# A change to a kernel

A Trainium2 kernel in raw Bass. Each change is traced through the code before it is run; then its result is given, and at the end why.

## The inputs

From the reference program:

~~~python
D_MODEL = 1024
BATCH = 1
SEQ = 512
DEPTH = 2
MLA_HEADS = 8
MLA_NOPE = 64
MLA_ROPE = 32
MLA_V = 64
Q_LORA = 384
KV_LORA = 256
MLA_WIDTH = MLA_HEADS * MLA_V
DIL_PAIRS = ((128, 1), (512, 4), (2048, 16))
DIL_GROUPS = 3
DIL_HEADS = 8
DIL_HD = 64
DIL_WIDTH = DIL_HEADS * DIL_HD
ROT_DIM = DIL_HD // 4
MIX_WIDTH = MLA_WIDTH + DIL_WIDTH
ROPE_THETA = 500000.0
Q_BLOCK = 128
EPS = 1e-6
IN_SPLITS = (Q_LORA, KV_LORA, MLA_ROPE, MLA_WIDTH, 3 * DIL_GROUPS * DIL_WIDTH, DIL_WIDTH)
IN_WIDTH = Q_LORA + KV_LORA + MLA_ROPE + MLA_WIDTH + 3 * DIL_GROUPS * DIL_WIDTH + DIL_WIDTH
DEPTH_2 = 1
CHUNK = 64
N_HEADS = 16
N_KV_HEADS = 4
HEAD_DIM = 64
WINDOW = 128
WINDOW_CHUNKS = WINDOW // CHUNK
N_BUCKETS = 32
MAX_DISTANCE = 128
LRU_WIDTH = D_MODEL
LRU_BLOCKS = 16
LRU_BLOCK = LRU_WIDTH // LRU_BLOCKS
CONV_WIDTH = 4
LRU_C = 8.0
D_FF = 2816
RMS_EPS = 1e-6
Q_W = N_HEADS * HEAD_DIM
KV_W = N_KV_HEADS * HEAD_DIM
IN_W = Q_W + 2 * KV_W + 2 * LRU_WIDTH
N_BRANCHES = 2
def setup_inputs(seed=0):
    out = dict(first_inputs(seed))
    for name, value in second_inputs(seed + 1).items():
        if name != "x":
            out[name + "_2"] = value
    return out
def setup_inputs(seed=0):
    import zlib
    import numpy as np
    out = dict(_drawn_inputs(seed))
    spreads = {}
    factors = {'norm_g': 8.0,
     'q_norm_g': 8.0,
     'kv_norm_g': 8.0,
     'rg_a_b_2': 3.678,
     'attn_sinks_2': 8.0,
     'ffn2_post_g_2': 3.554}
    for name, (base, spread) in spreads.items():
        noise = np.random.default_rng([zlib.crc32(name.encode()), seed]).standard_normal(out[name].shape)
        drawn = base * np.exp(spread * noise) if base else spread * noise
        out[name] = __import__('jax').numpy.asarray(drawn.astype(out[name].dtype))
    for name, factor in factors.items():
        out[name] = (out[name] * factor).astype(out[name].dtype)
    return out
~~~

## The kernel

This version passes the check below. Parts that the changes do not touch are left out, as marked.

~~~python
from contextlib import ExitStack
import numpy as np
import concourse.bass as bass
from concourse import mybir
F32 = mybir.dt.float32
F32R = mybir.dt.float32r
BF16 = mybir.dt.bfloat16
ALU = mybir.AluOpType
ACT = mybir.ActivationFunctionType
AX = mybir.AxisListType
P = 128
S = 512
D = 1024
NT = S // P
# ... lines 15 to 17 left out
NOPE, ROPE, HD = 64, 32, 64
# ... lines 19 to 22 left out
CW = 256
# ... lines 24 to 38 left out
NEG = -1e30
# ... lines 40 to 59 left out
class Plan:
    def __init__(self):
# ... lines 62 to 65 left out
        self.pair = {}
        self.npair = 0
        self.reuse = {}
        self.last = [None, None]
# ... lines 70 to 76 left out
        self.items = []
        self.item_at = {}
        self.groups = []
        self.o_dve = self.o_act = 0
# ... lines 81 to 89 left out
        self.pair[key] = 3
# ... lines 91 to 99 left out
        self.pair[key] = pair
# ... lines 101 to 107 left out
        self.pair[key] = 2 + key[1] % 2
# ... lines 109 to 116 left out
        self.last[p] = key
# ... lines 118 to 122 left out
    def add_chunk(self, key, kt, cols, last):
        self.chunk[key] = len(self.chunks)
        self.chunks.append((key, kt, cols, last))
# ... lines 126 to 151 left out
    def attention(self, name, items, between):
        start = len(self.items)
        for it in items:
            n = len(self.items)
            it.update(n=n, first=it["t"] == 0, last=it["t"] == NT - 1)
            self.items.append(it)
            p = self.pair["item", n] = self.npair % 2
            self.npair += 1
# ... lines 160 to 165 stand in the diff
                it["o_dve"] = self.o_dve = self.o_dve + 1
                if it["kind"] != "mla":
                    self.o_act += 1
                it["o_act"] = self.o_act
            if len(self.items) == start + 2:
                between()
        self.item_at[name] = (start, len(self.items))
# ... lines 173 to 177 left out
def make_plan():
    pl = Plan()
    for k in range(NT):
        pl.aside(("xt", k), "a", 2 + k % 2)
    for L in range(DEPTH):
        pl.split(("x", L), KD)
        pl.norm(("x", L), KD)
        for hh in range(2):
            for w, g in DILATED_ORDER[hh]:
                if w in ("vv", "vw"):
# ... lines 188 to 192 left out
                    continue
                pl.gemm((w, L, hh, g), "d")
                pl.rope[w, L, hh, g] = len(pl.rope) + 1
            pl.attention(("dil", L, hh), [dict(kind="dil", L=L, t=t, j=2 * hh + jj, hh=hh, jj=jj)
                                          for jj in range(2) for t in range(NT)],
# ... lines 198 to 206 left out
        for j in range(4):
            pl.value(("dil", L, j))
# ... lines 209 to 259 left out
    for j in range(4):
        if j == 3:
            pl.event(("mo", 3, "first"))
# ... lines 263 to 283 left out
        pl.by[key] = "x"
        pl.reuse[f, "w2", p] = pl.last[p]
        pl.last[p] = key
# ... lines 287 to 290 left out
def build_program(nc, a, out):
    pl = make_plan()
    ctx = ExitStack()
    with ctx:
# ... lines 295 to 315 left out
        PR = place("PR", [P, 2, 2 * S])
# ... lines 317 to 331 left out
        LSM = place("LSM", [P, HEADS, NT])
        RLM = place("RLM", [P, HEADS, NT])
        RES = place("RES", [P, 2, NT, 2, 4])
        NAT = place("NAT", [P, 2, 2, 2, NT, 4])
# ... lines 336 to 340 left out
        SLS = place("SLS", [P, QH, NT], offset=small_at + 256)
        SEX = place("SEX", [P, QH, NT], offset=small_at + 512)
        SRL = place("SRL", [P, QH, NT], offset=small_at + 768)
        QSP = place("QSP", [P, 8])
        RI = place("RI", [P, 1, S])
        RC = place("RC", [P, 3, NT])
# ... lines 347 to 349 left out
        EPSC = place("EPSC", [P, 1])
# ... lines 351 to 365 left out
        OUN = view(9216, 4, 2, S)
        CATD = place("CATD", [P, 4, 2, S], F32R, offset=arena_at + 4 * 9216)
        GA = view(13312, NT, S)
        VRES = view(13312, NT, CW)
        GB = view(15360, NT, S)
# ... lines 371 to 373 left out
        MASK = place("MASK", [P, 5, 2 * P], BF16, offset=arena_at + 4 * 19456)
# ... lines 375 to 386 left out
        CATM = place("CATM", [P, 4, 2, S], F32R, offset=arena_at)
# ... lines 388 to 416 left out
        OSU = view(8192, KD, S)
# ... lines 418 to 441 left out
        PS = ctx.enter_context(nc.psum_tensor("PS", [P, 8 * S], F32))
        def bank(i, n=1):
            return PS[:, i * S:(i + n) * S]
# ... lines 445 to 491 left out
        nm_ready = sem("nm_ready")
        p_ready = sem("p_ready")
        t_ready = sem("t_ready")
        pt_dve = sem("pt_dve")
        pt_act = sem("pt_act")
        pv_done = sem("pv_done")
        o_dve = sem("o_dve")
        o_act = sem("o_act")
# ... lines 500 to 576 left out
        def cols(w, c0, n=CW):
# ... lines 578 to 620 left out
        def group_slot(t, f, g):
            g = g - SEVEN * FAST0[f]
            first = pl.chunk[f, "w1", 1] % 2
# ... lines 624 to 678 left out
        def by_residue(ap):
            return ap.rearrange("p (r i) -> p r i", r=NT)
# ... lines 681 to 684 left out
        def score_products(it):
# ... lines 686 to 695 left out
            elif it["kind"] == "dil":
                jj = it["jj"]
# ... lines 698 to 788 left out
        def _(sp):
# ... lines 790 to 796 left out
            for x, src in enumerate(chunk_source(pl.chunks[2][0])):
                sp.dma_start(half_of(THIRD, x), src).then_inc(landed[0], 16)
            at_row = VECTORS[0][1]
            n_dma = 0
            for name, n in VECTORS[1:]:
                src = a[name]
                src = src.rearrange("(k p) -> k p", p=P) if len(src.shape) == 1 else (
# ... lines 804 to 806 left out
                while done < n:
                    r = at_row % P
                    m = min(n - done, P - r)
                    sp.dma_start(ROWS[r:r + m, at_row // P, :], src[done:done + m, :]).then_inc(consts_in, 16)
# ... lines 811 to 814 left out
            def load(c, src):
# ... lines 816 to 821 left out
                sp.dma_start(slot(WS, c, kt, n), src).then_inc(landed[c % 2], 16)
# ... lines 823 to 881 left out
        def _(pool):
# ... lines 883 to 886 left out
            pool.dma_start(MASK[:, :, :], a["dil_mask"]).then_inc(tabs_in, 16)
# ... lines 888 to 905 left out
            for L in range(DEPTH):
# ... lines 907 to 922 left out
                pool.wait_ge(pv_done, pl.item_at["dil", L, 1][1])
# ... lines 924 to 933 left out
                pool.wait_ge(cat_lo, pl.val["dil", L, 3])
# ... lines 935 to 958 left out
            def residual(first, old, c):
                for k in range(2, KD):
                    pool.wait_ge(scaled_ready, first + k + 1)
                    nc.gpsimd.tensor_tensor(X[:, k, :], old[:, k, :], SUMMED[k][:, :], ALU.add).then_inc(x_new, 1)
                part = slice(2 * 512, 3 * 512)
                pool.wait_ge(piece_hi, 3 * (first // KD) + 3)
# ... lines 965 to 986 left out
        def _(pe):
# ... lines 988 to 1013 left out
            def feature_major(key, tiles=((0, P), (P, P)), new=None, norm=None, between=None, order=range(KD)):
# ... lines 1015 to 1019 left out
                for step, k in enumerate(order):
# ... lines 1021 to 1024 left out
                    if new and new[0] == "cat":
                        pe.wait_ge(cat_lo, pl.val[("mla" if k < 4 else "dil", new[1], k % 4)])
# ... lines 1027 to 1029 left out
                    if new and new[0] != "cat":
                        last = three_as_split(new, k, parts)
                        continue
# ... lines 1033 to 1035 left out
            def tile_by_tile(key):
# ... lines 1037 to 1040 left out
                for m in range(2):
                    cols_m = slice(m * P, (m + 1) * P)
# ... lines 1043 to 1046 left out
            def token_major(key):
# ... lines 1048 to 1051 left out
                for k in range(KD):
                    for t in range(NT):
                        tok = slice(t * P, (t + 1) * P)
# ... lines 1055 to 1057 left out
            def value_half(w, L, hh, part):
                c = pl.chunk[w, L, hh, part]
                weights(c)
                if part == 0:
# ... lines 1062 to 1065 left out
                    elif hh or L:
                        past = pl.item_at["dil", L, 0][1] if hh else pl.item_at["mla", L - 1][1]
                        results_taken(past)
# ... lines 1069 to 1072 left out
                for k in range(KD // 2):
                    for t in (2, 3, 0, 1):
                        if (w, hh, part, k) == ("vv", 0, 0, 0) and t < 2:
                            pe.wait_ge(*((inv_copied, pl.copied["x", L]) if t == 0 else (small_dve, 2)))
                        tok = slice(t * P, (t + 1) * P)
# ... lines 1078 to 1106 left out
            def norm_spread(name):
                b = bank(norm_bank(name))
                pe.wait_ge(wide_ready, pl.stat[name])
                for t in range(NT):
                    tok = slice(t * P, (t + 1) * P)
                    wide = (rms_columns(name)[:, t:t + 1].broadcast_to([P, P]) if waited_for(name)
                            else norm_tile(name)[:, tok])
                    last = nc.tensor.transpose(b[:, tok], wide, IDN[:, :])
                last.then_inc(inv_ready, 1)
            def results_taken(n):
                by_dve, by_act = results_before(n)
                if by_dve:
# ... lines 1119 to 1124 stand in the diff
                ahead = kind != "mla"
                def scores(n):
                    it = pl.items[n]
                    take_pair(("item", n))
                    if kind == "mla" and n == n0:
                        pe.wait_ge(stack_zero, it["L"] + 1)
                    if kind == "mla" and it["first"]:
# ... lines 1132 to 1134 left out
                    for b, c0, w, q, k, start in score_products(it):
                        acc = bank(2 * pl.pair["item", n] + b)
# ... lines 1137 to 1140 left out
                def turn(n):
                    it = pl.items[n]
                    if n == n0 and kind == "dil":
# ... lines 1144 to 1147 left out
                    for b in range(2):
                        pe.wait_ge(p_ready, 2 * n + 1 + b)
                        for k in blocks_of(it):
                            for r in range(2):
                                last = nc.tensor.transpose(turned_half(bank(4 + r), 4 * b + k),
                                                           PR[rows_of(r), n % 2, b * S + k * P:b * S + (k + 1) * P],
                                                           IDN[rows_of(r), rows_of(r)])
                        last.then_inc(t_ready, 1)
                def spread_sums(n):
                    it = pl.items[n]
# ... lines 1158 to 1160 left out
                        pe.wait_ge(gated_a, g)
                    for t in range(NT):
                        last = nc.tensor.transpose(bank(7)[:, t * P:(t + 1) * P],
                                                   RLB[:, 2 * t:2 * t + 2, :].rearrange("p h d -> p (h d)"), IDN[:, :])
                    last.then_inc(rlt_ready, 1)
                def values(n):
# ... lines 1167 to 1174 stand in the diff
                        elif kind == "dil":
                            pe.wait_ge(dve_out, pl.dve_out[filler_of[name]])
                            pe.wait_ge(w0_in if it["hh"] else v0_in, 16 * 12 * (it["L"] + 1))
                        else:
                            pe.wait_ge(act_out, pl.act_out["uv", it["L"], 1])
                    for dst, k, v, start, stop in value_products(it):
# ... lines 1181 to 1185 left out
                results_taken(n0)
# ... lines 1187 to 1189 left out
                for n in range(n0, n1 - 1):
# ... lines 1191 to 1195 left out
                    if not ahead and n > n0:
                        if pl.items[n - 1]["last"]:
# ... lines 1198 to 1208 left out
            def ffn(f):
                n0 = FAST0[f]
                def rows_turned(k):
# ... lines 1212 to 1215 left out
                    for t in range(NT):
                        tok = slice(t * P, (t + 1) * P)
                        last = nc.tensor.transpose(bank(6 + k % 2)[:, tok], X[:, k, tok], IDN[:, :])
                    last.then_inc(xt_ready, 1)
                def up(i):
                    for b, w in enumerate(("w1", "w3")):
# ... lines 1222 to 1226 left out
                        for k in range(KD):
                            if f == "f2" and i == 1 and b == 0:
                                rows_turned(k)
                            if i == 0 and b == 1:
                                if f == "f2":
                                    norm_between((f, "pre"), k)
                                elif k == 0:
                                    norm_sum(("fin",), KD)
                                    norm_sum((f, "pre"), KD)
                                elif k == 4:
# ... lines 1237 to 1241 left out
                            if i == 0 and b == 0:
                                last = three_as_split((f, "pre"), k, parts)
                                continue
# ... lines 1245 to 1289 left out
                for i in range(FFC):
# ... lines 1291 to 1293 left out
                    order = ([(k, m) for half in (w2_order[:4], w2_order[4:]) for k in range(2) for m in half]
                             if i == 0 else [(k, m) for m in w2_order for k in range(2)])
                    for step, (k, m) in enumerate(order):
# ... lines 1297 to 1303 left out
                        else:
                            t, h = divmod(w2_order.index(m), 2)
                            tok, feats = slice(t * P, (t + 1) * P), slice(h * S, (h + 1) * S)
# ... lines 1307 to 1505 left out
            for key in RECURRENCE_ORDER:
                if key[0] == "gates":
                    recurrence_gates(key[1])
                elif key[0] == "wv":
# ... lines 1510 to 1525 left out
            for j in range(8):
                feature_major(("gate", j), between=rest if j == 0 else None)
                if j < 4:
                    key = ("catb", j)
                    if j == 0:
                        results_taken(pl.item_at["swa",][1])
# ... lines 1532 to 1553 left out
        def _(act):
# ... lines 1555 to 1559 left out
            def hi_of_chunk(c):
# ... lines 1561 to 1565 left out
                if pl.chunks[c][0][0] == "ukv":
                    for k in range(kt):
                        ins = nc.scalar.activation(halves_apart(WH, c, k), halves_together(WS, c, k), ACT.Copy)
                    ins.then_inc(w_hi, 1)
                    return
                if pl.chunks[c][0][0:3:2] == ("in", 2):
                    nc.scalar.activation(last_latents(WH, c), last_latents(WS, c), ACT.Copy).then_inc(w_hi, 1)
                    return
                if pl.chunks[c][0][0] == "uq":
                    for dst, src in zip(query_put(WH, c), query_cut(WS, c)):
                        ins = nc.scalar.activation(dst, src, ACT.Copy)
                    ins.then_inc(w_hi, 1)
                    return
                nc.scalar.activation(WH[:, c % 2, 0:kt * n], staged(c, kt * n), ACT.Copy).then_inc(w_hi, 1)
            def hi_piece(c, i):
# ... lines 1581 to 1583 left out
                part = slice(i * 512, (i + 1) * 512)
                nc.scalar.activation(WH[:, c % 2, part], WS[:, c % 2, part], ACT.Copy
                                     ).then_inc(piece_hi if i < 3 else w_hi, 1)
            def squares(name, src, ks, ready=None):
                for k in ks:
                    if ready:
                        act.wait_ge(*ready(k))
# ... lines 1591 to 1595 left out
                    nc.scalar.activation(SQ[:, (n - 1) % 2, :], src(k), ACT.Square, scale=gain).then_inc(sq_ready, 1)
            def rms(name, width):
                act.wait_ge(sum_ready, pl.stat[name])
                if name == ("f1", "post"):
                    nc.scalar.activation(rms_columns(name), bank(norm_bank(name))[:, 0:NT], ACT.Sqrt, scale=1.0 / width
                                         ).then_inc(std_ready, 1)
                    return
                nc.scalar.activation(rms_columns(name), bank(norm_bank(name))[:, 0:NT], ACT.Sqrt,
                                     bias=EPSC[:, 0:1], scale=1.0 / width).then_inc(std_ready, 1)
            def hi_and_copy(name, k):
# ... lines 1606 to 1608 left out
                nc.scalar.activation(bank(6 + k % 2), X[:, k, :], ACT.Copy, scale=gain_of(name, k)).then_inc(x_up, 1)
            def hi_of_gained(name, k, after):
                act.wait_ge(*after)
                nc.scalar.activation(UH[:, k, :], X[:, k, :], ACT.Copy, scale=gain_of(name, k)).then_inc(hi_done, 1)
            def from_token_major(key, dst, func):
                ready(key)
                acc = pair(key).rearrange("p a (b n) -> p (a b) n", b=2)
                for t in range(NT):
                    ins = nc.scalar.activation(dst[:, t, :], acc[:, t, :], func, scale=RC[:, 2, t:t + 1])
                took(key, ins)
            def copy_inverse(name):
                act.wait_ge(inv_ready, pl.stat[name])
                dst = RI[:, 0, :] if before_products(name) else norm_tile(name)
                nc.scalar.activation(dst, inverse_rms(name), ACT.Copy).then_inc(inv_copied, 1)
# ... lines 1623 to 1627 left out
            def hi_of_products(name, kt, dst):
                for k in range(kt):
                    act.wait_ge(mul_ready, pl.mul[name, k])
                    nc.scalar.activation(dst(k), TMP[:, (pl.mul[name, k] - 1) % 2, :], ACT.Copy
                                         ).then_inc(hi_done, 1)
            def took(key, ins):
                ins.then_inc(act_out, 1)
            def ready(key):
                act.wait_ge(acc_ready, pl.acc[key])
            def exp_of_item(n, heads=(0, 1)):
                it = pl.items[n]
                kind, t, j = it["kind"], it["t"], it["j"]
                for b in heads:
                    act.wait_ge(nm_ready, 2 * n + 1 + b)
                    if n >= 2:
                        act.wait_ge(t_ready, 2 * n - 3 + b)
                    sc = bank(2 * pl.pair["item", n] + b)
                    pr = PR[:, n % 2, b * S:(b + 1) * S]
                    if kind == "mla":
                        h = 2 * j + b
                        last = nc.scalar.activation(pr, sc, ACT.Exp, bias=NMM[:, h, t:t + 1], scale=1.0,
                                                    accum_out=LSM[:, h, t:t + 1])
                    elif kind == "dil":
                        hh, h = it["hh"], 2 * it["jj"] + b
                        nc.scalar.activation(pr[:, 0:2 * P], sc[:, 0:2 * P], ACT.Exp,
                                             bias=NAT[:, hh, 0, 0, t, h:h + 1], scale=-1.0,
                                             accum_out=NAT[:, hh, 1, 0, t, h:h + 1])
                        last = nc.scalar.activation(pr[:, 2 * P:], sc[:, 2 * P:], ACT.Exp,
                                                    bias=RES[:, hh, t, 0, h:h + 1], scale=-1.0,
                                                    accum_out=RES[:, hh, t, 1, h:h + 1])
                    else:
                        w = min(t + 1, 2) * P
                        for u in range(2):
                            h = 4 * j + 2 * u + b
                            last = nc.scalar.activation(pr[:, u * 2 * P:u * 2 * P + w], sc[:, u * 2 * P:u * 2 * P + w],
                                                        ACT.Exp, bias=SNM[:, h, t:t + 1], scale=-1.0,
                                                        accum_out=SLS[:, h, t:t + 1])
                    last.then_inc(p_ready, 1)
            def turned(n):
                act.wait_ge(t_ready, 2 * n + 2)
                if n >= 2:
                    act.wait_ge(pv_done, n - 1)
                it = pl.items[n]
                nc.scalar.activation(used_half(it, PT[:, n % 2, S:]), used_half(it, bank(5)), ACT.Copy
                                     ).then_inc(pt_act, 1)
# ... lines 1673 to 1679 stand in the diff
                    act.wait_ge(o_dve, pl.items[pl.item_at["mla", L][0] + NT * j + NT - 1]["o_dve"])
                    dst, src = CATM[:, j, 0, :], GA[:, j, :]
                else:
                    act.wait_ge(val_ready, NT * L + j + 1)
                    dst, src = CATD[:, j, 0, :], GB[:, j, :]
                nc.scalar.activation(dst, src, ACT.Copy).then_inc(cat_hi, 1)
            def stack_high(h):
                for i in range(2):
                    ins = nc.scalar.activation(QRS[quarter(2 * (h % 2) + i), h // 2 % 2 * 2, :],
                                               QRH[quarter(h % 4), h // 4, :].bitcast(F32), ACT.Copy)
                ins.then_inc(stack_hi, 1)
            def sums_wide(it):
# ... lines 1692 to 1696 left out
                nc.scalar.activation(RLB.rearrange("p (t h) d -> p t h d", h=2),
                                     rl.unsqueeze(3).broadcast_to([P, NT, 2, HD]), ACT.Copy).then_inc(rl_ready, 1)
            def attention(name, filler):
                n0, n1 = pl.item_at[name]
                mla = name[0] == "mla"
                if not mla:
                    table(ACT.Exp)
                exp_of_item(n0)
                exp_of_item(n0 + 1)
                filler()
                for n in range(n0, n1):
                    more = n0 + 1 < n + 1 < n1
                    if more:
                        exp_of_item(n + 1, (0, 1) if mla else (0,))
                    turned(n)
                    if mla and pl.items[n]["last"]:
# ... lines 1713 to 1718 stand in the diff
                        hi_of_value(("mla", name[1], pl.items[n - 2]["j"]))
                if mla:
                    hi_of_value(("mla", name[1], HEADS // 2 - 1))
                else:
                    result(pl.items[n1 - 1])
                act.wait_ge(w_hi, pl.chunk[filler_of[name]] + 3)
            def ffn(f):
# ... lines 1726 to 1732 left out
                def rows_out(k):
                    act.wait_ge(xt_ready, k + 1)
                    nc.scalar.activation(XT[:, :, k * P:(k + 1) * P], bank(6 + k % 2).rearrange("p (t n) -> p t n", t=NT),
                                         ACT.Copy).then_inc(xt_out, 1)
# ... lines 1737 to 1739 left out
                def gained(k):
# ... lines 1741 to 1746 left out
                    nc.scalar.activation(AG[:, k, :], X[:, k, :], ACT.Copy, scale=gain_of((f, "pre"), k)
                                         ).then_inc(gained_ready, 1)
                def sums_hi(x):
# ... lines 1750 to 1753 left out
                    nc.scalar.activation(dst[:, :, :, :], SUMS[:, 2 * x:2 * x + 2], ACT.Copy).then_inc(s_hi, 1)
                def group_hi(i, j):
# ... lines 1756 to 1766 left out
                    nc.scalar.activation(group_slot(WH, f, g), group_source(i, j), ACT.Copy).then_inc(grp_hi, 1)
                def keep(i, x):
# ... lines 1769 to 1777 left out
                    nc.scalar.activation(dst, group_bank(f, x), ACT.Copy).then_inc(p_kept, 1)
# ... lines 1779 to 1783 left out
                def hidden_hi(i):
# ... lines 1785 to 1791 left out
                    nc.scalar.activation(by_tokens(f, hidden_slot(HH, i)), as_tokens(f, HID[:, 2 * i:2 * i + 2, :]),
                                         ACT.Copy).then_inc(hh_ready, 1)
                def first_down_hi():
                    c = c0 + 4
                    act.wait_ge(landed[c % 2], landing(c))
                    for k in range(2):
                        act.wait_ge(grp_done, SEVEN * (n0 + NFAST) - 2 + k)
                        nc.scalar.activation(slot(WH, c, 2, D)[:, k, :], slot(WS, c, 2, D)[:, k, :], ACT.Copy
# ... lines 1800 to 1818 left out
                if f == "f1":
                    rms(("fin",), D)
                    act.wait_ge(pre_scaled, 1)
                    nc.scalar.activation(RC[:, 2, :], RC[:, 2, :], ACT.Sqrt, bias=EPSC[:, 0:1], scale=1.0 / D
# ... lines 1823 to 1829 left out
                for k in range(KD):
                    if f == "f1":
                        gained(k)
                        continue
# ... lines 1834 to 1842 left out
                if f == "f2":
                    act.wait_ge(gain_in, 16)
                    nc.scalar.activation(GROW, GROW, ACT.Copy, scale=0.5).then_inc(gain_halved, 1)
# ... lines 1846 to 1854 left out
                if f == "f2":
                    for t in range(NT):
                        act.wait_ge(acc_ready, pl.acc[f, "w2 bank", 2 * t])
                        link(nc.scalar.activation(SQ[:, 0, :], bank(w2_order[2 * t]), ACT.Square,
                                                  accum_out=RC[:, 0, t:t + 1]))
                        nc.scalar.activation(RC[:, 2, t:t + 1], RC[:, 0, t:t + 1], ACT.Identity, bias=SK[:, t:t + 1],
                                             scale=1.0 / D).then_inc(row_squared, 1)
                        act.wait_ge(acc_ready, pl.acc[f, "w2 bank", 2 * t + 1])
                        link(nc.scalar.activation(SQ[:, 1, :], bank(w2_order[2 * t + 1]), ACT.Square,
                                                  accum_out=QSP[:, t:t + 1]))
                        nc.scalar.activation(RC[:, 1, t:t + 1], QSP[:, t:t + 1], ACT.Sqrt, bias=RC[:, 2, t:t + 1],
                                             scale=1.0 / D).then_inc(row_std, 1)
                    return
                for k in range(KD):
                    src = bank(w2_order[k])
# ... lines 1870 to 1883 left out
            for L in range(DEPTH):
                if L == 0:
# ... lines 1886 to 1890 left out
                    for f in range(4):
                        first_weights_hi(f, 0)
                        ready(("xt", f))
                        for k in (2 * f, 2 * f + 1):
                            nc.scalar.activation(UH[:, k, :], pair(("xt", f))[:, k % 2, :], ACT.Copy,
                                                 scale=gain_of(("x", L), k)).then_inc(hi_done, 1)
# ... lines 1897 to 1909 left out
                def values_out(w, hh):
                    ready((w, L, hh, 1))
                    dsts = (VRES, VD[:, 1, :, :]) if w == "vv" else (VD[:, 2, :, :], VDB)
                    for x, t in ((0, 2), (1, 2), (0, 3), (1, 3), (0, 0), (0, 1), (1, 0), (1, 1)):
                        ins = nc.scalar.activation(dsts[x][:, t, :], bank(4 + t)[:, x * CW:(x + 1) * CW], ACT.Copy,
                                                   scale=RC[:, 2, t:t + 1])
# ... lines 1916 to 1920 left out
                for hh in range(2):
# ... lines 1922 to 1931 left out
                    nc.scalar.activation(EW[:, :, :], EW[:, :, :], ACT.Exp).then_inc(merge_exp, 1)
                    if L == 0 and hh == 0:
                        act.wait_ge(small_dve, 4)
                        nc.scalar.activation(SP_[:, 1, :], SP_[:, 0, :], ACT.Exp, scale=-1.0).then_inc(small_act, 1)
# ... lines 1936 to 1955 left out
                nc.scalar.activation(KRS[:, :], bank(4), ACT.Copy).then_inc(krope_hi, 1)
# ... lines 1957 to 2000 left out
            def recurrence_sigmoids(j):
                for m in range(2):
# ... lines 2003 to 2011 left out
                    took(key, nc.scalar.activation(LA[:, i, :], pair(key)[:, 0, :], ACT.Sigmoid,
                                                   bias=col("rg_a_b_2", i)))
# ... lines 2014 to 2024 left out
            for i in range(KD):
# ... lines 2026 to 2031 left out
                nc.scalar.activation(LA[:, i, :], LA[:, i, :], ACT.Exp, scale=SP_[:, 2, i:i + 1]).then_inc(lru_a, 1)
                if i in (3, 7):
                    hi_of_chunk(pl.chunk["wq", i // 4] + 2)
            for i in range(KD):
                act.wait_ge(lru_2, i + 1)
                nc.scalar.activation(L2[:, i, :], L2[:, i, :], ACT.Sqrt, scale=-1.0).then_inc(lru_s, 1)
# ... lines 2038 to 2045 left out
            nc.scalar.activation(SEX[:, :, :], SEX[:, :, :], ACT.Exp).then_inc(sink_exp, 1)
            zh = operand(("mo",))[0]
            for j in range(8):
# ... lines 2049 to 2056 left out
                if j < 4:
                    act.wait_ge(dve_out, pl.dve_out["catb", j])
                    for k in range(2 * j, 2 * j + 2):
                        nc.scalar.activation(zh(k), OSU[:, k, :], ACT.Copy).then_inc(hi_done, 1)
            for j in range(4):
                for k in range(2 * j, 2 * j + 2):
                    nc.scalar.activation(UH[:, k, :], LA[:, k, :], ACT.Copy).then_inc(hi_done, 1)
                hi_of_chunk(pl.chunk["yb", j] + 2)
            for j in range(4):
                if j == 3:
                    for k in range(KD - 2):
                        act.wait_ge(merged, k // 2 + 1)
                        nc.scalar.activation(zh(k), G0[:, k, :], ACT.Copy).then_inc(hi_done, 1)
                hi_of_chunk(pl.chunk["ya", j] + 2)
            for k in range(KD - 2, KD):
                act.wait_ge(merged, k // 2 + 1)
                nc.scalar.activation(zh(k), G0[:, k, :], ACT.Copy).then_inc(hi_done, 1)
            table(ACT.Sqrt)
            for j in range(3):
# ... lines 2076 to 2081 left out
                for k in range(2 * j, 2 * j + 2):
                    copied = nc.scalar.activation(MO[:, k, :], pair(key)[:, k % 2, :], ACT.Copy,
                                                  scale=col("mix_post_g_2", k))
                took(key, copied)
            for m in range(2):
                src = pair(("mo", 3))[:, m, :]
# ... lines 2088 to 2093 left out
                copied = nc.scalar.activation(MO[:, 6 + m, :], src, ACT.Copy, scale=col("mix_post_g_2", 6 + m))
# ... lines 2095 to 2099 left out
        def _(dve):
# ... lines 2101 to 2106 left out
            def lo_of_chunk(c):
# ... lines 2108 to 2124 left out
                if pl.chunks[c][0][0] == "uq":
                    for lo, src, hi in zip(query_put(WL, c), query_cut(WS, c), query_put(WH, c)):
                        ins = tt(lo, src, hi.bitcast(F32), ALU.subtract)
# ... lines 2128 to 2131 left out
            def ready(key):
                dve.wait_ge(acc_ready, pl.acc[key])
            def add_squares(name, k0, kt):
                acc = norm_tile(name)
                for k in range(k0, kt):
# ... lines 2137 to 2144 left out
                    elif k == 0:
# ... lines 2146 to 2163 left out
            def normed(name, kt, src, gain, hi, lo):
                dve.wait_ge(inv_ready, pl.stat[name])
                def mul(k):
# ... lines 2167 to 2169 left out
                    nc.vector.scalar_tensor_tensor(out=TMP[:, b, :], in0=src(k), scalar=gain(k), in1=inverse_rms(name),
# ... lines 2171 to 2188 left out
            def by_rms(key, dst, src=None):
                ready(key)
                src = pair(key) if src is None else src
                tt(dst, src, RI[0:src.shape[0]].broadcast_to([src.shape[0], src.shape[1], S]), ALU.mult
# ... lines 2193 to 2206 left out
            half = ROPE // 2
            mask_mla = [(i + half) % ROPE for i in range(ROPE)]
            mask_dil = [i + 8 if i < 8 else i - 8 if i < 16 else i for i in range(32)]
            def rotated(key):
                ready(key)
# ... lines 2212 to 2220 left out
                dst = QK[:, 2 * g + "qk".index(w), :, :]
                if (w, g) != ("q", 0):
                    tt(dst, TMP[:, :, :], SQ[:, :, :], ALU.add).then_inc(rope_done, 1)
                    return
                for m in range(2):
                    of_r = [x[:, m, :].rearrange("p (r a i) -> p r a i", r=NT, a=NT) for x in (TMP, SQ)]
                    ins = tt(dst[:, m, :].rearrange("p (a r i) -> p r a i", r=NT, a=NT), of_r[0], of_r[1], ALU.add)
                ins.then_inc(rope_done, 1)
            def least(sc, add, first, out_):
                return nc.vector.tensor_tensor_reduce(out=sc, in0=sc, in1=add, scale=-HD_SCALE, scalar=first,
                                                      op0=ALU.add, op1=ALU.min, accum_out=out_)
            def maxima(n):
                it = pl.items[n]
                kind, t, j = it["kind"], it["t"], it["j"]
                for b in range(2):
                    ready(("item", n, b))
                    sc = bank(2 * pl.pair["item", n] + b)
                    if kind == "mla":
                        h = 2 * j + b
                        last = nc.vector.reduce_max(NMM[:, h, t:t + 1], sc, AX.X, negate=True)
                    elif kind == "dil":
                        hh, h = it["hh"], 2 * it["jj"] + b
                        least(sc[:, 0:2 * P], MASK[:, t, :], -2 * NEG, NAT[:, hh, 0, 0, t, h:h + 1])
                        last = least(sc[:, 2 * P:], MASK[:, NT, :], -2 * NEG, RES[:, hh, t, 0, h:h + 1])
                    else:
                        w = min(t + 1, 2) * P
                        for u in range(2):
                            h = 4 * j + 2 * u + b
                            last = least(sc[:, u * 2 * P:u * 2 * P + w], BIAS[:, h, 256 - w:256], NSK[:, h:h + 1],
                                         SNM[:, h, t:t + 1])
                    last.then_inc(nm_ready, 1)
            def turned(n):
                it = pl.items[n]
                dve.wait_ge(t_ready, 2 * n + 2)
                if n >= 2:
                    dve.wait_ge(pv_done, n - 1)
                nc.vector.tensor_copy(used_half(it, PT[:, n % 2, 0:S]), used_half(it, bank(4))).then_inc(pt_dve, 1)
            def sums_spread(it):
                n, j = it["n"], it["j"]
                dve.wait_ge(p_ready, 2 * n + 2)
                nc.vector.reciprocal(RLM[:, 2 * j:2 * j + 2, :], LSM[:, 2 * j:2 * j + 2, :]).then_inc(rl_done, 1)
            def result(it):
                n, j = it["n"], it["j"]
                if it["kind"] == "mla":
                    g = NT * it["L"] + j
                    dve.wait_ge(rlt_ready, g + 1)
                    dve.wait_ge(gate_a_ready, it["L"] + 1)
                    tt(GA[:, j, :], GA[:, j, :], bank(7), ALU.mult).then_inc(gated_a, 1)
                    dve.wait_ge(gated_a, g + 1)
                    dve.wait_ge(pv_done, n + 1)
# ... lines 2271 to 2278 stand in the diff
                cat, src = (CATM, GA) if kind == "mla" else (CATD, GB)
                tt(cat[:, j, 1, :], src[:, j, :], cat[:, j, 0, :].bitcast(F32), ALU.subtract).then_inc(cat_lo, 1)
            def merge(L, hh):
                n0, n1 = pl.item_at["dil", L, hh]
                dve.wait_ge(p_ready, 2 * n1)
                for t in range(NT):
                    for r in range(NT):
                        ins = nc.vector.tensor_copy(NAT[32 * r:32 * r + 32, hh, :, 1, t, :],
                                                    RES[32 * t:32 * t + 32, hh, r, :, :])
                link(ins)
                nm, l = (NAT[:, hh, x].rearrange("p x a h -> p x (a h)") for x in range(2))
# ... lines 2290 to 2302 left out
            def combine(L, j):
                key = ("wb", L, j)
                ready(key)
                tt(TMP[:, :, :], OUN[:, j, :, :], pair(key), ALU.mult).then_inc(dve_out, 1)
# ... lines 2307 to 2316 left out
            def attention(name, filler=None):
                n0, n1 = pl.item_at[name]
                mla = name[0] == "mla"
                maxima(n0)
                maxima(n0 + 1)
                if filler:
                    filler()
                for n in range(n0, n1):
                    it = pl.items[n]
                    if n0 + 1 < n + 1 < n1:
                        maxima(n + 1)
                    turned(n)
                    if mla and heads_to_stack(name, n):
                        stack_low(name, heads_to_stack(name, n))
                    if mla and it["last"]:
# ... lines 2332 to 2339 stand in the diff
                dve.wait_ge(w_split, pl.chunk[filler_of[name]] + 3)
            def lo_piece(c, i, before):
                if i < 3:
                    dve.wait_ge(piece_hi, before + i + 1)
                else:
                    dve.wait_ge(w_hi, c + 1)
                part = slice(i * 512, (i + 1) * 512)
# ... lines 2347 to 2349 left out
            def post(name, src, old, then, copied, c):
# ... lines 2351 to 2355 left out
                for k in range(KD + 2):
                    if k < KD:
                        dve.wait_ge(*copied(k))
                        tt(SUMMED[k][:, :], src(k), inverse_rms(name), ALU.mult).then_inc(scaled_ready, 1)
# ... lines 2360 to 2366 left out
            def ffn(f, then):
# ... lines 2368 to 2376 left out
                def scaled(i):
                    ready((f, "w1", i))
                    tt(up_scratch(i), pair((f, "w1", i)), RI[:, :, :].broadcast_to([P, 2, S]), ALU.mult
                       ).then_inc(dve_out, 1)
                def hidden(i):
                    ready((f, "w3", i))
# ... lines 2383 to 2740 left out
            def split_lo(name, ks, src, use):
                for k in ks:
                    dve.wait_ge(hi_done, pl.hi[name, k])
                    tt(operand(use)[1](k), src(k), operand(use)[0](k).bitcast(F32), ALU.subtract).then_inc(lo_done, 1)
# ... lines 2745 to 2825 left out
            dve.wait_ge(p_ready, 2 * len(pl.items))
# ... lines 2827 to 2932 left out
~~~

## The check

Each version is built for the chip and then run in the instruction-level simulator with its race detector on. The run must end, and the outputs must be finite and agree with the reference within bounds. A version can fail by a data race, a semaphore race, a deadlock, NaN or inf, wrong values, a read of memory that it has not written, or a refusal by the build. The simulator fills memory that was never written with NaN and refuses most reads of bytes that still belong to an earlier tile. The race detector takes semaphore waits and drains, with what follows from them, as order. Queue order serves between TensorE's matmuls and transposes, except in the row-tile case below; on another engine it does not order a compute instruction's write after an earlier compute instruction's read, whatever the distance. It also counts as data races, when nothing orders them, two engines on one PSUM bank and 32-partition quadrant, reads included; two matmuls from different row tiles of one tiling mode into one bank and quadrant; and two Pool instructions in which different Q7 cores both read or both write the same 16 partitions, the cores being counted from each operand's start partition. A wait on an engine's compute instruction covers its earlier compute instructions. Most reads of SBUF or PSUM bytes last written under another tensor's name are refused, padding included.

## Change 1, to the kernel above

~~~diff
--- before.py
+++ after.py
@@ -160,6 +160,9 @@
             self.reuse["item", n] = self.last[p]
             for b in range(2):
                 self.event(("item", n, b))
+            if it["t"] == 1 and it["kind"] != "mla":
+                it["o_dve"] = self.o_dve = self.o_dve + 1
+                it["o_act"] = self.o_act = self.o_act + 1
             if it["last"]:
                 it["group"] = len(self.groups)
                 self.groups.append(it)
@@ -1119,6 +1122,14 @@
                     pe.wait_ge(o_dve, by_dve)
                 if by_act:
                     pe.wait_ge(o_act, by_act)
+            def halves_taken(n):
+                t = pl.items[n]["t"]
+                if t == 0:
+                    half = pl.items[n - 3]
+                    pe.wait_ge(o_dve, half["o_dve"])
+                    pe.wait_ge(o_act, half["o_act"])
+                elif t == 2:
+                    results_taken(n - 2)
             def attention(name, filler):
                 n0, n1 = pl.item_at[name]
                 kind = name[0]
@@ -1167,8 +1178,11 @@
                     it = pl.items[n]
                     pe.wait_ge(pt_dve, n + 1)
                     pe.wait_ge(pt_act, n + 1)
-                    if it["first"]:
-                        results_taken(n)
+                    if kind == "mla":
+                        if it["first"]:
+                            results_taken(n)
+                    elif n >= n0 + NT:
+                        halves_taken(n)
                     if n == n0:
                         if kind == "swa":
                             pe.wait_ge(dve_out, pl.dve_out[filler_of[name]])
@@ -1673,7 +1687,8 @@
             def result(it):
                 act.wait_ge(pv_done, it["n"] + 1)
                 dst = OUN[:, it["j"], 1, :] if it["kind"] == "dil" else OSU[:, 2 * it["j"] + 1, :]
-                nc.scalar.activation(dst, bank(7), ACT.Copy).then_inc(o_act, 1)
+                half = slice(0, 2 * P) if it["t"] == 1 else slice(2 * P, S)
+                nc.scalar.activation(dst[:, half], bank(7)[:, half], ACT.Copy).then_inc(o_act, 1)
             def hi_of_value(key):
                 kind, L, j = key
                 if kind == "mla":
@@ -1713,6 +1728,8 @@
                         sums_wide(pl.items[n])
                     if n > n0 and pl.items[n - 1]["last"] and not mla:
                         result(pl.items[n - 1])
+                    if pl.items[n]["last"] and not mla:
+                        result(pl.items[n - 2])
                     if more and not mla:
                         exp_of_item(n + 1, (1,))
                     if n > n0 + 1 and pl.items[n - 2]["last"] and mla:
@@ -2271,8 +2288,13 @@
                     tt(GA[:, j, :], GA[:, j, :], bank(6), ALU.mult).then_inc(o_dve, 1)
                     return
                 dve.wait_ge(pv_done, n + 1)
-                dst = OUN[:, j, 0, :] if it["kind"] == "dil" else OSU[:, 2 * j, :]
-                nc.vector.tensor_copy(dst, bank(6)).then_inc(o_dve, 1)
+                if it["kind"] == "dil":
+                    half = slice(0, 2 * 32) if it["t"] == 1 else slice(2 * 32, P)
+                    dst, src = by_residue(OUN[:, j, 0, :])[:, :, half], by_residue(bank(6))[:, :, half]
+                else:
+                    half = slice(0, 2 * P) if it["t"] == 1 else slice(2 * P, S)
+                    dst, src = OSU[:, 2 * j, half], bank(6)[:, half]
+                nc.vector.tensor_copy(dst, src).then_inc(o_dve, 1)
             def lo_of_value(key):
                 kind, L, j = key
                 dve.wait_ge(cat_hi, pl.val[key])
@@ -2332,8 +2354,10 @@
                         sums_spread(it)
                     if n > n0 and pl.items[n - 1]["last"]:
                         result(pl.items[n - 1])
-                    if mla and n - n0 in (6, 13, 14):
-                        lo_of_value(("mla", name[1], (6, 13, 14).index(n - n0)))
+                    if it["last"] and not mla:
+                        result(pl.items[n - 2])
+                    if mla and n - n0 in (9, 13, 14):
+                        lo_of_value(("mla", name[1], (9, 13, 14).index(n - n0)))
                 result(pl.items[n1 - 1])
                 if mla:
                     lo_of_value(("mla", name[1], HEADS // 2 - 1))
~~~

### Trace

1. The diff, hunk by hunk.
 - Plan.attention: non-"mla" items with t == 1 get their own `o_dve` and `o_act` numbers.
 - PE: new `halves_taken(n)` waits on `o_dve` and `o_act`.
 - PE `values`: "mla" keeps `results_taken` at `first`; other kinds call `halves_taken(n)` from n0+4 on.
 - ACT `result`: copies half of bank 7 to half of OUN or OSU.
 - ACT `attention`: a new `result(pl.items[n - 2])` at each non-mla last item, after `turned(n)`.
 - DVE `result`: copies half of bank 6; for "dil" through `by_residue`.
 - DVE `attention`: the same extra `result(n - 2)`; the mla index 6 becomes 9.

2. Counting. Take one non-mla call with 8 items, n0 = 0 and counters at 0. Item 1 gets o_dve = 1, o_act = 1; item 3 gets 2, 2; item 5 gets 3, 3; item 7 gets 4, 4. On DVE, `result(items[1])` is issued at n = 3, `result(items[3])` at n = 4, `result(items[5])` at n = 7, and `result(items[7])` after the loop. ACT issues them in the same order. The increments therefore match the numbers. The "mla" item keeps one o_dve per group and an unchanged o_act. `results_before` is left out; its caller only names two totals. The numbering holds on the printed lines.

3. Which columns form a half? For "swa" and for ACT's bank 7, t = 0, 1 would be columns 0..255. For "dil" on DVE, `by_residue` gives [P, 4, 128], and 0:64 of the last axis takes the 32-wide pieces of t = 0 and 1. That agrees with `dst[:, m, :].rearrange("p (a r i) -> p r a i", ...)` in `rotated` and with the RES-to-NAT copies by 32 rows in `merge`. The destination columns in `value_products` are left out, so this is agreement with the printed layout only. Both halves together cover all 512 columns of OUN and OSU, so no destination byte goes unwritten. The views are 3-D copies from PSUM to SBUF, legal for the Vector engine; ACT reads PSUM and writes SBUF, also legal.

4. The mla index. ACT issues `hi_of_value` for j = 0 at its n - n0 = 5. DVE's `lo_of_value` at 9 waits `cat_hi` at `pl.val[key]`. ACT at 5 needs `t_ready` and `o_dve` of the first group, which DVE gives at its n - n0 = 4. Does moving the wait from 6 to 9 block anything? The order of the lo instructions is unchanged (9, 13, 14, then the tail), and later issue on DVE removes no increment that its earlier trips wait for in the printed lines. Users of `cat_lo` for mla come in the output product. No cycle shows.

5. Can the new early `result` deadlock? At n = 3 ACT waits `pv_done >= 2`. `turned(3)` just before it has already waited `pv_done >= n - 1 = 2`. The same holds on DVE. The wait adds nothing and is met. `halves_taken(4)` waits for item 1's numbers, 1 and 1, issued by both engines at n = 3, before their trip 4. `halves_taken(6)` calls `results_taken(4)`, meaning the previous group's totals, which DVE and ACT produce at their n = 4. ACT's item-3 `result` needs only `pv_done >= 4`, so PE can meet it without passing `values(6)`. No cycle arises.

6. Question: while the early half is being read, can PE be writing the same bank? At n = 3 ACT runs `turned(3)`, whose copy does `.then_inc(pt_act, 1)` to 4, and then `nc.scalar.activation(dst[:, half], bank(7)[:, half], ACT.Copy).then_inc(o_act, 1)` after `pv_done >= 2`. DVE does the like: the `pt_dve` copy, then the copy out of bank 6.
 PE `values(3)` waits `pt_dve >= 4` and `pt_act >= 4`, both incremented by instructions ahead of the half copies. Its other printed condition is `elif n >= n0 + NT: halves_taken(n)`; with n = 3 and n0 = 0 this is false. So once the two PT copies complete, PE is free to issue the item-3 value matmuls, while ACT reads bank 7 and DVE reads bank 6.
 Could an earlier PE instruction wait for the copies? Lines 1181 to 1185 and 1191 to 1208 are partly left out. The printed waits on o_dve and o_act sit in `results_taken` and `halves_taken`, and the plan numbers for item 1 are used only in `halves_taken` at n = 4. Nothing printed orders the copies against `values(3)`.

7. Do the items of one group write the banks that are read? The result of a group used to be one copy of bank 6 and one of bank 7 after its last item, so the group's items fill these two banks between them, and the new halves still come from banks 6 and 7. The half copies span all 128 partitions, hence all four quadrants. Item 3 fills columns of the second half in the same banks. The Trainium skill's PSUM page says that accesses by two engines collide by bank and quadrant even at disjoint columns, reads included, and advises guarding by bank × quadrant and not by address. Disjoint column halves therefore give no protection.

8. The second group, n = 4 to 7. `values(4)` now waits only for item 1's half: o_dve >= 1 and o_act >= 1. DVE and ACT issue `result(items[3])` at their trip 4, after `pv_done >= 4`, reading the upper half of banks 6 and 7. PE's `values(4)` also needs pt_dve >= 5 and pt_act >= 5, which `turned(4)` gives before that result. So PE writes item 4's columns into banks 6 and 7 while the upper halves are read: a second pair of the same kind, now introduced on purpose by the weaker wait. Only `values(6)` waits for the full totals. At n = 7 the first pair repeats with `values(7)`.

9. The other risk, that a start flag in `value_products` clears written-bits during a half read, changes only bits and not data per the same page; the flags are in left-out lines and are not needed here. The last group ends with `result(items[7])` after pv_done 8, and the next attention starts with `results_taken(n0)`, which covers it.

10. Weighing. Counters, layouts and progress hold on the printed lines. The unordered access of TensorE writes in `values(3)` and `values(4)` against the half copies from banks 6 and 7 occurs in every dil and swa call, with no semaphore between them. The forecast is that the race detector reports a PSUM bank conflict on the first dilated attention, before any value could matter.

Verdict before the run: it fails with a data race (chance of passing: 4 in 100).

### Result

The version failed with a data race.

~~~text
PsumBankConflict: PSUM bank conflict (core 0): PE WRITE(PS) and the earlier DVE READ(PS) both use PSUM bank 6, partitions 0-31, and nothing orders them: the earlier instruction is DVE instruction #118 and engine PE is only synchronized with DVE instructions through #117.
Prior Instruction I-17157 : DVE TensorCopy wait:S[pv_done]>=2 out=[dt.float32@ARENA_57_set+9216:[[20480, 128], [128, 4], [1, 64]]] in=[dt.float32@PS_set+3072:[[4096, 128], [128, 4], [1, 64]]]  update:S[o_dve]++1
Current Instruction I-1595 :  PE Matmult wait:S[pt_act]>=4 out=[dt.float32@PS_set+3168:[[4096, 64], [128, 4], [1, 32]]] in=[dt.float32@PT_56_set+1024:[[2048, 128], [512, 2], [1, 64]], dt.float32@ARENA_57_set+6656:[[20480, 128], [1, 64]]] start_tensor_calc=True stop_tensor_calc=False tile_size=(128, 64) tile_position=(0, 0) 
~~~

## Trying a fix

Step 6 found this pair. `I-17157` is the DVE copy of item 1's half, `pv_done>=2`. `I-1595` is item 3's matmul, `pt_act>=4`, at column 96 of bank 6. Step 8 names the same slip for item 4. Whole-bank waits are needed; the order between item 2's products and the copies is not printed.

~~~diff
--- before.py
+++ after.py
@@ -1124,11 +1124,7 @@
                     pe.wait_ge(o_act, by_act)
             def halves_taken(n):
-                t = pl.items[n]["t"]
-                if t == 0:
-                    half = pl.items[n - 3]
-                    pe.wait_ge(o_dve, half["o_dve"])
-                    pe.wait_ge(o_act, half["o_act"])
-                elif t == 2:
-                    results_taken(n - 2)
+                half = pl.items[n - 2]
+                pe.wait_ge(o_dve, half["o_dve"])
+                pe.wait_ge(o_act, half["o_act"])
             def attention(name, filler):
                 n0, n1 = pl.item_at[name]
@@ -1179,8 +1175,7 @@
                     pe.wait_ge(pt_dve, n + 1)
                     pe.wait_ge(pt_act, n + 1)
-                    if kind == "mla":
-                        if it["first"]:
-                            results_taken(n)
-                    elif n >= n0 + NT:
+                    if it["first"]:
+                        results_taken(n)
+                    elif kind != "mla" and it["last"]:
                         halves_taken(n)
                     if n == n0:
@@ -1686,5 +1681,5 @@
                                      ).then_inc(pt_act, 1)
             def result(it):
-                act.wait_ge(pv_done, it["n"] + 1)
+                act.wait_ge(pv_done, it["n"] + (2 if it["t"] == 1 else 1))
                 dst = OUN[:, it["j"], 1, :] if it["kind"] == "dil" else OSU[:, 2 * it["j"] + 1, :]
                 half = slice(0, 2 * P) if it["t"] == 1 else slice(2 * P, S)
@@ -2288,5 +2283,5 @@
                     tt(GA[:, j, :], GA[:, j, :], bank(6), ALU.mult).then_inc(o_dve, 1)
                     return
-                dve.wait_ge(pv_done, n + 1)
+                dve.wait_ge(pv_done, n + (2 if it["t"] == 1 else 1))
                 if it["kind"] == "dil":
                     half = slice(0, 2 * 32) if it["t"] == 1 else slice(2 * 32, P)
~~~

The early copies now start after item 2's products, and item 3's products wait for both copies. Each next group waits for the previous group's full totals, so both banks are guarded whole. Item 2's products need nothing from trip 3 beyond what precedes the copies, so no printed cycle appears. The remaining risk is a left-out reader that counts `o_act` or `o_dve` per group, or an output buffer that is now written earlier; passing is more likely than not. Chance of passing: 73 in 100.

The patched version passed the check.

The run confirms that the patched program meets no fault in the check; it was not run on a chip. The patch cures the fault and keeps the split copies. It gives up the overlap of item 3's products with the early copies, and of the next group's first item with the later copies. Whether the raised `pv_done` counts are needed rests on left-out PE order; no run tested them alone.

## Why change 1 failed

The rule that two engines may not share a bank × quadrant unordered, at whatever columns, stands in the message and in the Trainium skill's PSUM page. That page measures a TensorE write beside a VectorE access at disjoint columns as a collision error with wrong reads, so a run on the chip would be harmed whenever the two overlap.

Before the change, one whole copy of each bank followed the group's last item, and `results_taken(n)` at each `first` held back the next group.

The trace in hindsight. Step 6 decided it, with step 7 supplying the bank × quadrant rule. The bank 7 pair with ACT was not reported. Nor was the second pair of step 8, `values(4)` against the item-3 copies; the patched version orders it, since `results_taken(n)` stands at every `first`. Steps 2, 5 and 9 lean on the left-out `results_before`. Step 3's destination columns lean on left-out lines; the message bears them out for item 3 in bank 6 only.

To carry over. When a PSUM evacuation is split so that one half is read while later matmuls fill the other, check for order both ways: from the last matmul issued into that bank and quadrant before the read to the read, and from the read to the next matmul there. Disjoint columns give no protection.
